# A change to a kernel

A Trainium2 kernel in raw Bass. Each change is traced through the code before it is run; then its result is given, and at the end why.

## The inputs

From the reference program:

~~~python
D_MODEL = 1024
BATCH = 1
SEQ = 512
DEPTH = 1
CHUNK = 64
EPS = 1e-6
ROPE_THETA = 10000.0
NEG_INF = -1e30
ATT_HEADS = 8
ATT_KV_HEADS = 2
ATT_HEAD_DIM = D_MODEL // ATT_HEADS
WINDOW = 128
WINDOW_CHUNKS = WINDOW // CHUNK
RET_HEADS = D_MODEL // 256
RET_QK_DIM = 256
RET_V_DIM = 512
PEER_HEADS = 8
N_KEYS = 128
N_EXPERTS = N_KEYS * N_KEYS
PEER_QUERY_DIM = 256
PEER_TOPK = 16
PEER_TOKEN_BLOCK = 128
PLE_DIM = 256
ATT_Q_W = ATT_HEADS * ATT_HEAD_DIM
ATT_KV_W = ATT_KV_HEADS * ATT_HEAD_DIM
RET_QK_W = RET_HEADS * RET_QK_DIM
RET_V_W = RET_HEADS * RET_V_DIM
IN_SPLITS = (ATT_Q_W, ATT_KV_W, ATT_KV_W, RET_QK_W, RET_QK_W, RET_V_W, RET_V_W, D_MODEL, D_MODEL)
IN_W = sum(IN_SPLITS)
kernel_name = "hybrid_swa_retention_peer_block"
_drawn_inputs = setup_inputs
def setup_inputs(seed: int = 0) -> dict:
    key = jax.random.key(seed)
    ks = jax.random.split(key, 20)
    f32 = jnp.float32
    nrm = lambda k, shape, scale: jax.random.normal(k, shape, f32) * scale
    gain = lambda k, shape: 1.0 + 0.02 * jax.random.normal(k, shape, f32)
    return {
        "x": nrm(ks[0], (BATCH, SEQ, D_MODEL), 1.0),
        "p": nrm(ks[1], (DEPTH, BATCH, SEQ, PLE_DIM), 1.0),
        "mix_norm": gain(ks[2], (DEPTH, D_MODEL)),
        "w_in": nrm(ks[3], (DEPTH, D_MODEL, IN_W), D_MODEL ** -0.5),
        "attn_sinks": nrm(ks[4], (DEPTH, ATT_HEADS), 1.0),
        "w_o_att": nrm(ks[5], (DEPTH, ATT_Q_W, D_MODEL), ATT_Q_W ** -0.5),
        "w_o_ret": nrm(ks[6], (DEPTH, RET_V_W, D_MODEL), RET_V_W ** -0.5),
        "w_out": nrm(ks[7], (DEPTH, D_MODEL, D_MODEL), D_MODEL ** -0.5),
        "ffn_norm": gain(ks[8], (DEPTH, D_MODEL)),
        "w_peer_query": nrm(ks[9], (DEPTH, D_MODEL, PEER_HEADS * PEER_QUERY_DIM), D_MODEL ** -0.5),
        "peer_sub_keys": nrm(ks[10], (DEPTH, 2, N_KEYS, PEER_QUERY_DIM // 2), (PEER_QUERY_DIM // 2) ** -0.5),
        "peer_down": nrm(ks[11], (DEPTH, N_EXPERTS, D_MODEL), D_MODEL ** -0.5),
        "peer_up": nrm(ks[12], (DEPTH, N_EXPERTS, D_MODEL), PEER_HEADS ** -0.5),
        "ple_norm": gain(ks[13], (DEPTH, D_MODEL)),
        "w_ple_gate": nrm(ks[14], (DEPTH, D_MODEL, D_MODEL), D_MODEL ** -0.5),
        "w_ple_proj": nrm(ks[15], (DEPTH, PLE_DIM, D_MODEL), PLE_DIM ** -0.5),
        "final_norm": gain(ks[16], (D_MODEL,)),
    }
def setup_inputs(seed=0):
    import zlib
    import numpy as np
    out = dict(_drawn_inputs(seed))
    spreads = {}
    factors = {'attn_sinks': 8.0, 'ple_norm': 38.508, 'final_norm': 8.173}
    for name, (base, spread) in spreads.items():
        noise = np.random.default_rng([zlib.crc32(name.encode()), seed]).standard_normal(out[name].shape)
        drawn = base * np.exp(spread * noise) if base else spread * noise
        out[name] = __import__('jax').numpy.asarray(drawn.astype(out[name].dtype))
    for name, factor in factors.items():
        out[name] = (out[name] * factor).astype(out[name].dtype)
    return out
~~~

## The kernel

This version passes the check below. Parts that the changes do not touch are left out, as marked.

~~~python
from contextlib import ExitStack
import numpy as np
import concourse.bass as bass
from concourse import mybir
F32 = mybir.dt.float32
F32R = mybir.dt.float32r
U32 = mybir.dt.uint32
ALU = mybir.AluOpType
ACT = mybir.ActivationFunctionType
AX_X = mybir.AxisListType.X
D, S, CHUNK, EPS = 1024, 512, 64, 1e-6
AH, AKV, ADH = 8, 2, 128
RH, RDK, RDV = 4, 256, 512
PH, NKEY, TOPK = 8, 128, 16
PLE = 256
NEG = -1e30
P = 128
KT = D // P
TT = S // P
# ... lines 20 to 26 left out
UW = 1024
RAW = 4
RING = 8
# ... lines 30 to 52 left out
UNITS = weight_units()
NU = len(UNITS)
UNIT = {k: n for n, k in enumerate(UNITS)}
DN0, UP0 = UNIT[("dn", 0)], UNIT[("up", 0)]
LEAD = 5
# ... lines 58 to 91 left out
for _k, _n in OUT.items():
# ... lines 93 to 97 left out
        _units = [LAST_UNIT[_k]]
    for _u in _units:
        USED_AT[_u] = _n
# ... lines 101 to 116 stand in the diff
        def sem(name):
            return ctx.enter_context(nc.semaphore(name))
        xT = sb("xT", [P, KT, S])
        raw = sb("raw", [P, RAW, UW])
        w_hi = sb("w_hi", [P, RING, UW], F32R)
        w_lo = sb("w_lo", [P, RING, UW], F32R)
        h_hi = sb("h_hi", [P, KT, S], F32R)
        h_lo = sb("h_lo", [P, KT, S], F32R)
        b_hi = sb("b_hi", [P, KT, S], F32R)
        b_lo = sb("b_lo", [P, KT, S], F32R)
        small = sb("small", [P, SMALL])
        ident, ones = small[:, 0:128], small[:, 128:256]
        iota = small[:, 256:384]
# ... lines 130 to 134 left out
        def cut(at, n):
            assert at + n <= SCRATCH, (at, n)
            return scr[:, at:at + n]
        def cut3(at, a, b):
            return cut(at, a * b).rearrange("p (a b) -> p a b", a=a)
        yacc = cut3(0, KT, S)
        tile2 = cut3(4096, 2, S)
        prod = cut(5120, S)
# ... lines 143 to 163 left out
        rope_a = cut3(13824, 2, S)
        mask = cut(12800, 1024).rearrange("p (t k) -> p t k", t=TT)
        k_swap, q_swap = cut3(9728, 2, S), cut3(11776, 2, S)
        smax, negmax, psum4, esink, rden = (misc[:, 48 + 4 * n:52 + 4 * n] for n in range(5))
        s12 = cut(5632, 4096).rearrange("p (m t k) -> p m t k", m=8, t=TT)
        taken = cut(11776, 1024).rearrange("p (t k) -> p t k", t=TT)
# ... lines 170 to 198 stand in the diff
        hi_done = sem("hi_done")
        lo_done = sem("lo_done")
        proj_done = sem("proj_done")
# ... lines 202 to 209 left out
        sq_ready, sq_used, ss_done = sem("sq_ready"), sem("sq_used"), sem("ss_done")
# ... lines 211 to 213 left out
        h_hi_ready, h_ready = sem("h_hi_ready"), sem("h_ready")
# ... lines 215 to 227 left out
        ks_done, s12_ready, s12_free = sem("ks_done"), sem("s12_ready"), sem("s12_free")
        top_ready, gexp_ready = sem("top_ready"), sem("gexp_ready")
        sel_ready, selT_done = sem("sel_ready"), sem("selT_done")
# ... lines 231 to 236 stand in the diff
        acts_landed = [sem("acts_landed0"), sem("acts_landed1")]
        wgt_ready, wgt_hi_ready, wgt_split = sem("wgt_ready"), sem("wgt_hi_ready"), sem("wgt_split")
        up_done, up_added = sem("up_done"), sem("up_added")
        p_hi_ready, p_split, pproj_ready = sem("p_hi_ready"), sem("p_split"), sem("pproj_ready")
# ... lines 241 to 244 left out
        w_rounds = w_d[0:NU // RAW * RAW].rearrange("(r s) p n -> s r p n", s=RAW)
        gate_quads = gate_d.rearrange("g p (i b n) -> b i p g n", b=2, n=JQ * TG)
        act_quads = act_d.rearrange("(i b a) p n -> b i p a n", b=2, a=2)
        gate_pairs = gate_d.rearrange("(i b) p n -> b i p n", b=2)
# ... lines 249 to 256 stand in the diff
            eng.wait_ge(proj_done, OUT[key] + 1)
        def wait_used(eng, u):
            kind, e = UNITS[u]
            if kind == "dn":
                eng.wait_ge(z_done, e + 1)
            elif kind == "up":
                eng.wait_ge(up_done, e + 1)
# ... lines 264 to 268 left out
        def _(sp):
            sp.dma_start(raw[:, 0, :], w_d[0]).then_inc(landed[0], 16)
            sp.dma_start(small[:, :], small_d).then_inc(small_landed, 16)
            for i in range(KT // 2):
                sp.dma_start(xT[:, 2 * i:2 * i + 2, :], xT_d[:, 2 * i:2 * i + 2, :]).then_inc(x_landed[i], 16)
            for s in range(1, RAW):
                sp.dma_start(raw[:, s, :], w_d[s]).then_inc(landed[s], 16)
# ... lines 276 to 279 left out
            for u in range(NU // RAW * RAW, NU):
                sp.wait_ge(lo_done, u - RAW + 1)
                sp.dma_start(raw[:, u % RAW, :], w_d[u]).then_inc(landed[u % RAW], 16)
            for k in range(KT):
                sp.wait_ge(final_ready, k + 1)
                sp.dma_start(out_d[:, k, :], final[:, k, :]).then_inc(stored, 16)
            sp.wait_ge(stored, 16 * KT)
        @block.gpsimd
        def _(pool):
# ... lines 289 to 301 stand in the diff
            tiles = [4]
            def upper(u, u_mod):
                s = u_mod % RAW
                sc.wait_ge(landed[s], 4 * (u - s) + 16)
                if isinstance(u, int) and u >= RING:
                    wait_used(sc, u - RING)
                nc.scalar.activation(w_hi[:, u_mod, :], raw[:, s, :], ACT.Copy).then_inc(hi_done, 1)
# ... lines 309 to 316 left out
            def to_tile(key, func):
                src = output(key)
# ... lines 319 to 326 left out
            def swap_halves(r, dst):
                z = tile2[:, (tiles[0] - 1) % 2, :]
                for half in range(2):
                    at = slice(64 * half, 64 * half + 64)
                    other = slice(64 - 64 * half, 128 - 64 * half)
                    sc.dma_start(dst[at, r % 2, :], z[other]).then_inc(swapped[r % 2], 16)
            def square(r, k):
# ... lines 334 to 337 left out
                dst = sq[:, k % 2, :] if k else ssum
                nc.scalar.activation(dst, xT[:, k, :], ACT.Square).then_inc(sq_ready, 1)
# ... lines 340 to 345 left out
            def norm_upper(r, k):
                sc.wait_ge(normed_ready, KT * r + k + 1)
                nc.scalar.activation(h_hi[:, k, :], normed[:, k % 2, :], ACT.Copy).then_inc(h_hi_ready, 1)
# ... lines 349 to 356 left out
            sc.dma_start(rope_r[:, :, :], rope_r_d).then_inc(rope_r_landed, 16)
            for i in range(2):
                sc.dma_start(decay[:, i, :], decay_d[i]).then_inc(decay_landed[i], 16)
# ... lines 360 to 363 left out
            def transposed_upper(i, cs):
                for c in cs:
                    sc.wait_ge(tr_done, 4 * i + c + 1)
                    nc.scalar.activation(b_hi[:, c, :], bank[:, 6 + c % 2, :], ACT.Copy).then_inc(b_hi_ready, 1)
            for i in range(RH):
                if i > 0:
# ... lines 370 to 373 left out
                    if i + 1 < RH:
                        sc.wait_ge(rs_ready, 4 * i)
                        sc.dma_start(decay[:, (i + 1) % 2, :], decay_d[i + 1]).then_inc(decay_landed[(i + 1) % 2], 16)
                for t in range(TT):
                    src = output(("rv", i, t))
                    if i > 0 and t == 0:
                        sc.wait_ge(y_done, TT * i)
                    nc.scalar.activation(r_v_hi[:, t, :], src, ACT.Copy).then_inc(rv_hi_ready, 1)
                    if i > 0 and t == 0:
                        transposed_upper(i - 1, (2, 3))
                for t in range(TT):
                    src = output(("rg", i, t))
                    nc.scalar.activation(r_g[:, t, :], src, ACT.Silu).then_inc(rg_ready, 1)
# ... lines 387 to 390 left out
            sc.dma_start(rope_a[:, :, :], rope_a_d).then_inc(rope_a_landed, 16)
# ... lines 392 to 394 left out
            for t in range(TT):
                src = output(("av", t))
                nc.scalar.activation(a_v[:, t, :], src[:, 0:AKV * ADH], ACT.Copy).then_inc(av_ready, 1)
# ... lines 398 to 402 left out
            sc.dma_start(mask, mask_d).then_inc(mask_landed, 16)
            for m in range(1, KT - 2):
                to_tile(("gr", m), ACT.Sigmoid)
            for i in range(AH + 4):
# ... lines 407 to 418 left out
                if 0 <= i - 3 < AH:
# ... lines 420 to 423 left out
                    nc.scalar.activation(a_pT.rearrange("p t b q -> p (t b q)"),
                                         bank[:, 5:7, :].rearrange("p a b -> p (a b)"), ACT.Copy).then_inc(pT_ready, 1)
                if 0 <= i - 4 < AH:
# ... lines 427 to 430 left out
                    nc.scalar.activation(b_hi[:, h, :], bank[:, 7, :], ACT.Copy).then_inc(b_hi_ready, 1)
            for m in range(1, KT):
                to_tile(("ga", m), ACT.Sigmoid)
            for m in range(KT):
                sc.wait_ge(yacc_ready, RH * KT + m + 1)
                nc.scalar.activation(h_hi[:, m, :], yacc[:, m, :], ACT.Copy).then_inc(h_hi_ready, 1)
                run_ahead(UNIT[("ga", KT - 1)] + 4 + m)
            for m in range(KT):
                run_ahead(UNIT[("out", m)] + 4)
# ... lines 440 to 445 stand in the diff
                    sc.wait_ge(s12_free, m - 7)
                nc.scalar.activation(s12[:, m % 8].rearrange("p t k -> p (t k)"), bank[:, 2 + m % 2, :],
                                     ACT.Copy).then_inc(s12_ready, 1)
# ... lines 449 to 458 left out
            sc.wait_ge(qp_ready, RAW_Q)
            for m in range(RAW_Q, 2 * PH):
                src = output(("pq", m))
                sc.wait_ge(ks_done, m - 1)
                nc.scalar.activation(tile2[:, m % 2, :], src, ACT.Copy).then_inc(qp_ready, 1)
# ... lines 464 to 468 left out
            def gelu(i, c):
                e = STEP * i + c
                u = DN0 + LEAD + e
                if isinstance(i, int) and i == 0:
                    upper(u, u % RING)
                else:
                    sc.wait_ge(z_done, e - (RING - LEAD - 1))
                    upper(u, (DN0 + LEAD + c) % RING)
# ... lines 477 to 483 stand in the diff
                        act_written[c // 2 % 2], 16)
            def stage_gates(j, q):
                b, t = q // (TG // 4), 4 * (q % (TG // 4))
                if t == 0 and not isinstance(j, int):
                    sc.wait_ge(gate_written[b], 16 * j)
                sc.wait_ge(oh_used, 16 * j + (q + 1))
                nc.scalar.activation(stage[:, b, :, t:t + 4].rearrange("p j t -> p t j"), scattered(q),
                                     ACT.Copy).then_inc(stage_ready, 1)
            def store_gates(j, b):
                sc.wait_ge(stage_ready, 16 * j + 8 * (b + 1))
                sc.dma_start(gate_pairs[b][j], stage[:, b].rearrange("p j t -> p (j t)")).then_inc(gate_written[b], 16)
            def gelu_turn(i):
                for c in range(STEP):
                    gelu(i, c)
            def read_back(i, b):
                sc.dma_start(gates[:, b].rearrange("p g j t -> p g (j t)"), gate_quads[b][i]).then_inc(gate_landed[b], 16)
                for par in range(2):
                    sc.wait_ge(act_written[par], 32 * i + 16 * (b + 1))
                sc.dma_start(acts[:, b].rearrange("p (a j) t -> p a (j t)", a=2), act_quads[b][i]).then_inc(acts_landed[b], 16)
            def gate_turn(j):
                for c in range(STEP):
                    stage_gates(j, 2 * c)
                    gelu(j + (FIRST_Z + 1), c)
                    stage_gates(j, 2 * c + 1)
                    if c == 1 and not isinstance(j, int):
                        store_gates(j - 1, 1)
# ... lines 510 to 535 stand in the diff
                    e = STEP * i + c
                    if isinstance(i, int):
                        upper(UP0 + LEAD + e, (UP0 + LEAD + e) % RING)
                    else:
                        sc.wait_ge(up_done, e - (RING - LEAD - 1))
                        upper(UP0 + LEAD + e, (UP0 + LEAD + c) % RING)
                    if not last or c + AHEAD < STEP:
                        weight_upper(e + AHEAD, (c + AHEAD) % STEP)
                    if not last and c % JQ == JQ - 1:
                        sc.wait_ge(wgt_ready, e + 1)
                        read_back(i + 1, c // JQ)
            for c in range(STEP):
                if c == STEP - 1:
                    for e in range(AHEAD):
                        weight_upper(e, e)
                gelu(NKEY // STEP - 1, c)
                if c == 2:
                    for b in range(2):
# ... lines 554 to 569 stand in the diff
                sc.wait_ge(up_added, k + 1)
                gained_upper(2, k, h_hi)
# ... lines 572 to 587 left out
        def _(pe):
            def mm3(out, a_hi, a_lo, c_hi, c_lo, first, last):
                nc.tensor.matmul(out, a_hi, c_hi, start=first, stop=False)
                nc.tensor.matmul(out, a_hi, c_lo, start=False, stop=False)
                return nc.tensor.matmul(out, a_lo, c_hi, start=False, stop=last)
# ... lines 593 to 646 left out
            def retention_out(i):
                pe.wait_ge(b_ready, 4 * (i + 1))
                for m in range(KT):
                    columns(("wor", i, m), b_hi, b_lo, kt=4, u=UNIT[("wor", 4 * i + m // 2)],
                            at=P * (m % 2), width=2 * P)
# ... lines 652 to 747 left out
            def key_scores(m):
                pe.wait_ge(qp_ready, m + 1)
                if m >= 2:
                    pe.wait_ge(s12_ready, m - 1)
# ... lines 752 to 755 left out
            for m in range(2 * PH):
                if m < RAW_Q:
                    columns(("pq", m), b_hi, b_lo, tiles=(u_ready, KT) if m == 0 else None,
# ... lines 759 to 764 stand in the diff
                    key_scores(m - 1)
            key_scores(2 * PH - 1)
            def down(i, c, halfway=None):
                e = STEP * i + c
                pe.wait_ge(lo_done, e + (DN0 + 1))
                if isinstance(i, int) and i == 0 and c < 2:
                    pe.wait_ge(proj_free[c], (OUT[("pp", 0)] + 1 - c) // 2)
                else:
                    pe.wait_ge(act_ready, e - 1)
                s = (DN0 + c) % RING
# ... lines 775 to 790 stand in the diff
                                               start=n == 1, stop=n == 2)
                ins.then_inc(oh_used, 1)
            def scatter_turn(j):
                for c in range(STEP):
                    down(j + (FIRST_Z + 1), c, halfway=lambda: scatter(j, 2 * c))
                    scatter(j, 2 * c + 1)
            down_turn(0)
            with pe.Fori(1, FIRST_Z) as i:
# ... lines 799 to 814 stand in the diff
                pe.wait_ge(wgt_split, e + 1)
# ... lines 816 to 826 stand in the diff
                    up(i, c)
            up_turn(0)
# ... lines 829 to 835 stand in the diff
                        width=4 * P)
            for m in range(KT):
                embed(m)
            for m in range(KT):
                columns(("pg", m), h_hi, h_lo, tiles=(u_ready, 2 * KT) if m == 0 else None,
# ... lines 841 to 846 left out
        def _(ve):
            steps = [0]
            tiles = [0]
            def step(ins):
                steps[0] += 1
                ins.then_inc(dve_step, 1)
                ve.wait_ge(dve_step, steps[0])
            counts = {}
            def mark(ins, signal):
                counts[signal.name] = counts.get(signal.name, 0) + 1
                ins.then_inc(signal, 1)
                ve.wait_ge(signal, counts[signal.name])
            tt, ts, stt = nc.vector.tensor_tensor, nc.vector.tensor_scalar, nc.vector.scalar_tensor_tensor
            def gained_lower(r, k, lo, hi):
                ve.wait_ge(u_hi_ready, KT * r + k + 1)
                stt(out=lo[:, k, :], in0=xT[:, k, :], scalar=gains[:, r, k:k + 1], in1=hi[:, k, :].bitcast(F32),
                    op0=ALU.mult, op1=ALU.subtract).then_inc(u_ready, 1)
            def add_square(r, k):
                if k > 0:
                    ve.wait_ge(sq_ready, KT * r + k + 1)
                    if k > 1:
                        ve.wait_ge(sq_used, (KT - 1) * r + k - 1)
                    tt(ssum, ssum, sq[:, k % 2, :], ALU.add).then_inc(sq_used, 1)
# ... lines 870 to 945 left out
            for i in range(RH):
# ... lines 947 to 959 left out
                for j in range(TT):
                    ve.wait_ge(rs_done, TT * i + j + 1)
                    n = S - P * j
                    at = slice(S_AT[j], S_AT[j] + n)
# ... lines 964 to 1040 left out
            def scaled_query(m):
                key = ("pq", m)
                wait_output(ve, key)
                if m >= 2:
# ... lines 1045 to 1102 stand in the diff
                return x[:, :, j, q // quads, c:c + 4].unsqueeze(3).to_broadcast([P, 2, 4, P])
# ... lines 1104 to 1155 stand in the diff
                add_square(2, m)
            norm_scale(2)
            for m in range(KT):
                key = ("pg", m)
                wait_output(ve, key)
                mark(tt(tile2[:, tiles[0] % 2, :], proj_bank(key), rrms, ALU.mult), scaled_ready)
# ... lines 1162 to 1168 stand in the diff
            for k in range(KT):
                stt(out=final[:, k, :], in0=xT[:, k, :], scalar=gains[:, 3, k:k + 1], in1=rrms,
                    op0=ALU.mult, op1=ALU.mult).then_inc(final_ready, 1)
def constants():
    f = np.float32
# ... lines 1174 to 1195 left out
def kernel(**inputs):
# ... lines 1197 to 1217 left out
    for n, (kind, i) in enumerate(UNITS):
# ... lines 1219 to 1223 left out
    sinks = np.broadcast_to(a["attn_sinks"][0], (P, AH))
    sub_keys = a["peer_sub_keys"][0].transpose(2, 0, 1).reshape(P, 2 * NKEY)
    small = np.ascontiguousarray(np.concatenate([fixed, gains, sinks, sub_keys], 1))
    nc = bacc.Bacc("TRN2", target_bir_lowering=False, num_devices=1, dynamic_dma_scratch_size=1024)
# ... lines 1228 to 1233 stand in the diff
    block_program(nc, *args)
    r = run_bass_kernel_spmd(nc, [arrays], core_ids=[0])
    return r.results[0]["outT"].transpose(2, 1, 0).reshape(1, S, D)
~~~

## The check

Each version is built for the chip and then run in the instruction-level simulator with its race detector on. The run must end, and the outputs must be finite and agree with the reference within bounds. A version can fail by a data race, a semaphore race, a deadlock, NaN or inf, wrong values, a read of memory that it has not written, or a refusal by the build. The simulator fills memory that was never written with NaN and refuses most reads of bytes that still belong to an earlier tile.

## Change 1, to the kernel above

~~~diff
--- before.py
+++ after.py
@@ -101,16 +101,43 @@
 S_AT = [sum(S - P * i for i in range(j)) for j in range(TT)]
 SMALL = 3 * P + 4 * KT + AH + 2 * NKEY
 SCRATCH = 15104
+TD = S - P
+TDT = TD // P
 TG = 32
-NTG = S // TG
+NTG = TD // TG
 JQ = 4
 STEP = 8
-FIRST_Z = 6
+FIRST_Z = 8
 AHEAD = 2
 RAW_Q = 4
-def block_program(nc, xT_d, w_d, small_d, rope_r_d, decay_d, rope_a_d, mask_d, pT_d, out_d):
+NPAIR = PH * TOPK
+U_SLOTS = 4
+V_SLOTS = 6
+DOTS_HEAD = TOPK
+PLAIN_HEADS = 4
+DOTS_EARLY = (PH - PLAIN_HEADS + 1) * DOTS_HEAD
+DOTS_TURN = 6
+DOTS_LATE = DOTS_EARLY + DOTS_TURN * (NTG // 2)
+DOT_QUADS = (1, 4, 6, 9, 11, 14)
+AXPY_LAG = 8
+def fetch_down_at(n):
+    if n < DOTS_EARLY:
+        return DN0 + 6 + 3 * n // 4
+    if n < DOTS_LATE:
+        j, r = divmod(n - DOTS_EARLY, DOTS_TURN)
+        return DN0 + STEP * (FIRST_Z + 1 + j) - 6 + 4 * r // 3
+    return DN0 + NKEY - 14 + n - DOTS_LATE
+def up_unit_of(n):
+    return 15 * n // 16
+FETCH_DOWN, FETCH_UP, ADD_UP_AT = {}, {}, {}
+for _n in range(NPAIR):
+    FETCH_DOWN.setdefault(fetch_down_at(_n), []).append(_n)
+    FETCH_UP.setdefault(UP0 + LEAD + up_unit_of(_n), []).append(_n)
+    ADD_UP_AT.setdefault(up_unit_of(_n) + AXPY_LAG, []).append(_n)
+def block_program(nc, xT_d, w_d, small_d, rope_r_d, decay_d, rope_a_d, mask_d, pT_d, down_d, up_d, out_d):
     gate_d = nc.dram_tensor("gate_scratch", (NTG, P, NKEY * TG), F32, kind="Internal").ap()
-    act_d = nc.dram_tensor("act_scratch", (NKEY // 2, P, 2 * S), F32, kind="Internal").ap()
+    act_d = nc.dram_tensor("act_scratch", (NKEY // 2, P, 2 * TD), F32, kind="Internal").ap()
+    x_d = nc.dram_tensor("x_scratch", (P, KT, S), F32, kind="Internal").ap()
     with ExitStack() as ctx:
         def sb(name, shape, dt=F32):
             return ctx.enter_context(nc.sbuf_tensor(name, shape, dt))
@@ -170,29 +197,35 @@
         cand = cut(0, 1024).rearrange("p (t k) -> p t k", t=TT)
         val = cut(9728, 1024).rearrange("p (t m k) -> p t m k", t=TT, m=2 * PH)
         idx = cut(10752, 1024).bitcast(U32).rearrange("p (t m k) -> p t m k", t=TT, m=2 * PH)
-        idxf = cut(5632, 1024).rearrange("p (t m k) -> p t m k", t=TT, m=2 * PH)
         top = cut(2048, 512).rearrange("p (t h k) -> p t h k", t=TT, h=PH)
         pos = cut(2560, 512).bitcast(U32).rearrange("p (t h k) -> p t h k", t=TT, h=PH)
-        posu = cut(3072, 512).bitcast(U32).rearrange("p (t h k) -> p t h k", t=TT, h=PH)
-        posf = cut(3584, 512).rearrange("p (t h k) -> p t h k", t=TT, h=PH)
-        pick = cut(0, 2048).rearrange("p (h k j) -> p h k j", h=PH, k=TOPK)
-        row_s = cut(6656, 512).rearrange("p (t n) -> p t n", t=TT)
-        col_s = cut(7168, 512).rearrange("p (t n) -> p t n", t=TT)
-        gate_s = cut(7680, 512).rearrange("p (t n) -> p t n", t=TT)
+        posu = cut(3072, 128).bitcast(U32).rearrange("p (t a k) -> p t a k", t=TT, a=2)
+        posf = cut(3200, 128).rearrange("p (t a k) -> p t a k", t=TT, a=2)
+        idxf = cut(3328, 128).rearrange("p (t a k) -> p t a k", t=TT, a=2)
+        sel_s = cut(1024, 1024).rearrange("p (a t n) -> p a t n", a=2, t=TT)
+        gate_s = cut(3584, 512).rearrange("p (t n) -> p t n", t=TT)
+        expert_of = cut(14592, NPAIR).bitcast(U32)
+        dots, gate_sparse, act_sparse = cut(14720, NPAIR), cut(14848, NPAIR), cut(14976, NPAIR)
+        u_ring = xT.rearrange("p k t -> p (k t)").rearrange("p (r n) -> p r n", r=U_SLOTS)
+        v_ring = cut3(6912, V_SLOTS, D)
+        def v_slot(n):
+            return v_ring[:, n % V_SLOTS, :]
         gsum = misc[:, 72:104]
         stage = cut(0, 8192).rearrange("p (b j t) -> p b j t", b=2, t=TG)
-        gate_hi = b_lo[:, 7, :]
-        gate_lo = cut3(8192, TT, P)
+        gate_hi = b_lo[:, 7, 0:TD]
+        gate_lo = cut3(8192, TDT, P)
+        keysT = cut3(8704, 2, TD)
         onehots = [b[:, 0:6, :].rearrange("p a n -> p (a n)").rearrange("p (b n q k) -> p b n q k", b=2, q=4, n=3)
                    for b in (b_hi, b_lo)]
         def onehot(q, x, n):
             return onehots[q // 2 % 2][:, q % 2, n, x, :]
-        act = cut3(13056, 4, S)
-        gates = cut(0, 4096).rearrange("p (b g j t) -> p b g j t", b=2, g=NTG, j=JQ)
-        acts = cut(4096, 4096).rearrange("p (b j t) -> p b j t", b=2, j=JQ)
-        wgt = cut3(8192, 2, S)
+        act = cut3(13056, 4, TD)
+        gates = cut(0, 8 * TD).rearrange("p (b g j t) -> p b g j t", b=2, g=NTG, j=JQ)
+        acts = cut(8 * TD, 8 * TD).rearrange("p (b j t) -> p b j t", b=2, j=JQ)
+        wgt = cut3(16 * TD, 2, TD)
         pT = cut3(10240, 2, S)
-        pproj = cut3(0, KT, S)
+        y_tok = cut3(0, TT, D)
+        pproj = [cut(at, S) for at in (*range(5632, 8704, S), *range(9728, 10752, S))]
         final = cut3(0, KT, S)
         bank = ctx.enter_context(nc.psum_tensor("bank", [P, 8, 512], F32))
         landed = [sem(f"landed{i}") for i in range(RAW)]
@@ -231,6 +264,13 @@
         oh_compared, oh_ready, oh_used = sem("oh_compared"), sem("oh_ready"), sem("oh_used")
         stage_ready = sem("stage_ready")
         gate_written = [sem("gate_written0"), sem("gate_written1")]
+        x_spilled, x_back = sem("x_spilled"), sem("x_back")
+        htok_done, expert_ready, dot_done = sem("htok_done"), sem("expert_ready"), sem("dot_done")
+        u_landed = [sem(f"u_landed{i}") for i in range(U_SLOTS)]
+        v_landed = [sem(f"v_landed{i}") for i in range(V_SLOTS)]
+        keysT_ready, dots_gelu, act_sparse_ready = sem("keysT_ready"), sem("dots_gelu"), sem("act_sparse_ready")
+        axpy_done, up_tile_done = sem("axpy_done"), sem("up_tile_done")
+        y_act_ready, y_dve_ready, yT_done = sem("y_act_ready"), sem("y_dve_ready"), sem("yT_done")
         z_done, act_ready = sem("z_done"), sem("act_ready")
         act_written = [sem("act_written0"), sem("act_written1")]
         gate_landed = [sem("gate_landed0"), sem("gate_landed1")]
@@ -249,8 +289,14 @@
         act_pairs = act_d.rearrange("(i a) p n -> a i p n", a=STEP // 2)
         def scattered(q):
             return bank[:, 2 + q % 2, :].rearrange("p (t j) -> p t j", t=4)
-        keys_T = bank[:, 4:6, :].rearrange("p n (i b c) -> p n i b c", i=NTG // 2, b=2)
-        gates_T = bank[:, 6:8, :].rearrange("p n (i b c) -> p n i b c", i=NTG // 2, b=2)
+        keys_T = keysT.rearrange("p n (i b c) -> p n i b c", i=NTG // 2, b=2)
+        gates_T = bank[:, 6:8, 0:TD].rearrange("p n (i b c) -> p n i b c", i=NTG // 2, b=2)
+        iota_p = bank[:, 6, TD:S]
+        pick = bank[:, 7, :].rearrange("p (a k j) -> p a k j", a=2, k=TOPK)
+        h_tok = bank[:, 4:6, :].rearrange("p b n -> p (b n)")
+        y_sparse = bank[:, 4:6, :].rearrange("p b n -> p (b n)")
+        UP_BANKS = ((6, 7), (2, 3), (0, 1))
+        YT_BANKS = (6, 7, 2, 3, 4, 5, 6, 7)
         def proj_bank(key):
             return bank[:, OUT[key] % 2, :]
         def wait_output(eng, key):
@@ -289,13 +335,36 @@
             def lower(s):
                 return nc.gpsimd.tensor_tensor(w_lo[:, s, :], raw[:, s % RAW, :], w_hi[:, s, :].bitcast(F32),
                                                ALU.subtract)
-            with pool.Fori(0, NU // RING) as r:
+            first = min(FETCH_DOWN) // RING
+            with pool.Fori(0, first) as r:
                 for s in range(RING):
                     pool.wait_ge(hi_done, RING * r + (s + 1))
                     lower(s).then_inc(lo_done, 1)
-            for u in range(NU // RING * RING, NU):
+            for u in range(first * RING, NU):
                 pool.wait_ge(hi_done, u + 1)
                 lower(u % RING).then_inc(lo_done, 1)
+                for n in FETCH_DOWN.get(u, ()):
+                    if n == 0:
+                        pool.wait_ge(x_spilled, 16)
+                        pool.wait_ge(sq_ready, 2 * KT)
+                        pool.wait_ge(h_ready, 3 * KT)
+                    if n % TOPK == 0:
+                        pool.wait_ge(expert_ready, n // TOPK + 1)
+                    if n >= U_SLOTS:
+                        pool.wait_ge(dot_done, n - U_SLOTS + 1)
+                    pool.indirect_dma_start(u_ring[:, n % U_SLOTS, :], None, down_d,
+                                            bass.IndirectOffsetOnAxis(ap=expert_of[:, n:n + 1], axis=0)
+                                            ).then_inc(u_landed[n % U_SLOTS], 16)
+                for n in FETCH_UP.get(u, ()):
+                    if n == 0:
+                        for b in range(2):
+                            pool.wait_ge(gate_written[b], 16 * (NTG // 2))
+                        pool.wait_ge(p_split, 2)
+                    if n >= V_SLOTS:
+                        pool.wait_ge(axpy_done, n - V_SLOTS + 1)
+                    pool.indirect_dma_start(v_slot(n), None, up_d,
+                                            bass.IndirectOffsetOnAxis(ap=expert_of[:, n:n + 1], axis=0)
+                                            ).then_inc(v_landed[n % V_SLOTS], 16)
         @block.scalar
         def _(sc):
             ahead = [0]
@@ -440,6 +509,7 @@
                 sc.wait_ge(x_ready, m + 1)
                 gained_upper(1, m, b_hi)
                 square(1, m)
+            sc.dma_start(x_d, xT[:, :, :]).then_inc(x_spilled, 16)
             def key_scores(m):
                 sc.wait_ge(ks_done, m + 1)
                 if m >= 8:
@@ -477,7 +547,7 @@
                 sc.wait_ge(z_done, e + 1)
                 if c % 2 == 0 and not (isinstance(i, int) and STEP * i + c < 4):
                     sc.wait_ge(act_written[c // 2 % 2], 32 * i + 16 * (c // 4))
-                nc.scalar.activation(act[:, c % 4, :], bank[:, c % 2, :], ACT.Gelu_apprx_tanh).then_inc(act_ready, 1)
+                nc.scalar.activation(act[:, c % 4, :], bank[:, c % 2, 0:TD], ACT.Gelu_apprx_tanh).then_inc(act_ready, 1)
                 if c % 2 == 1:
                     sc.wait_ge(act_ready, e + 1)
                     sc.dma_start(act_pairs[c // 2][i], act[:, c % 4 - 1:c % 4 + 1, :].rearrange("p a t -> p (a t)")).then_inc(
@@ -510,26 +580,32 @@
                     if c == 5:
                         store_gates(j, 0)
             gelu_turn(0)
-            gelu_turn(1)
+            with sc.Fori(1, FIRST_Z - 1) as i:
+                gelu_turn(i)
             sc.wait_ge(top_ready, 1)
             nc.scalar.activation(gate_s.rearrange("p t n -> p (t n)"), gate_s.rearrange("p t n -> p (t n)"),
                                  ACT.Exp).then_inc(gexp_ready, 1)
-            with sc.Fori(2, FIRST_Z + 1) as i:
-                gelu_turn(i)
+            gelu_turn(FIRST_Z - 1)
+            for c in range(STEP):
+                gelu(FIRST_Z, c)
+                if c == 1:
+                    sc.wait_ge(selT_done, 1)
+                    for n in range(2):
+                        nc.scalar.activation(keysT[:, n, :], bank[:, 2 + n, 0:TD], ACT.Copy).then_inc(keysT_ready, 1)
             gate_turn(0)
             sc.dma_start(pT[:, :, :], pT_d).then_inc(p_landed, 16)
             with sc.Fori(1, NTG // 2) as j:
                 gate_turn(j)
             store_gates(NTG // 2 - 1, 1)
             sc.wait_ge(p_landed, 16)
-            sc.wait_ge(oh_used, S // 4)
+            sc.wait_ge(oh_used, TD // 4)
             for k in range(2):
                 nc.scalar.activation(b_hi[:, 6 + k, :], pT[:, k, :], ACT.Copy).then_inc(p_hi_ready, 1)
             def weight_upper(e, c):
                 sc.wait_ge(wgt_ready, e + 1)
                 if not isinstance(e, int) or e >= 4:
                     sc.wait_ge(up_done, e - 3)
-                nc.scalar.activation(b_hi[:, c % 4, :], wgt[:, c % 2, :], ACT.Copy).then_inc(wgt_hi_ready, 1)
+                nc.scalar.activation(b_hi[:, c % 4, 0:TD], wgt[:, c % 2, :], ACT.Copy).then_inc(wgt_hi_ready, 1)
             def up_turn(i):
                 last = isinstance(i, int) and i > 0
                 for c in range(STEP):
@@ -554,16 +630,28 @@
                         sc.wait_ge(gate_written[b], 16 * (NTG // 2))
                     read_back(0, 0)
                     read_back(0, 1)
+            sc.wait_ge(dot_done, NPAIR)
+            nc.scalar.activation(dots, dots, ACT.Gelu_apprx_tanh).then_inc(dots_gelu, 1)
             up_turn(0)
+            sc.dma_start(xT[:, :, :], x_d).then_inc(x_back, 16)
             with sc.Fori(1, NKEY // STEP - 1) as i:
                 up_turn(i)
             up_turn(NKEY // STEP - 1)
             ahead[0] = UP0 + NKEY + LEAD
+            def evict(t, b, at):
+                nc.scalar.activation(y_tok[:, t, at], bank[:, b, :], ACT.Copy).then_inc(y_act_ready, 1)
+            sc.wait_ge(wgt_ready, NKEY)
+            sc.wait_ge(axpy_done, NPAIR)
+            evict(TDT, 4, slice(0, 512))
+            for t in range(TDT):
+                if t < TDT - 1:
+                    sc.wait_ge(up_tile_done, t + 1)
+                else:
+                    sc.wait_ge(up_done, NKEY)
+                evict(t, UP_BANKS[t][0], slice(0, 512))
             def embed(m):
                 src = output(("pp", m))
-                if m == 0:
-                    sc.wait_ge(wgt_ready, NKEY)
-                nc.scalar.activation(pproj[:, m, :], src, ACT.Copy).then_inc(pproj_ready, 1)
+                nc.scalar.activation(pproj[m], src, ACT.Copy).then_inc(pproj_ready, 1)
                 sc.wait_ge(pproj_ready, m + 1)
                 sc.sem_inc(free_of(("pp", m)), 1)
             for k in range(KT):
@@ -759,6 +847,12 @@
                             spread_at=1 if m == 1 else None)
                 else:
                     columns(("pq", m), h_hi, h_lo, tiles=(h_ready, 2 * KT) if m == RAW_Q else None)
+                if m == RAW_Q:
+                    for k in range(KT):
+                        for n, h in enumerate((h_hi, h_lo)):
+                            ins = nc.tensor.matmul(h_tok[:, P * k:P * k + P], h[:, k, TD:S].bitcast(F32), ident,
+                                                   start=n == 0, stop=n == 1)
+                    ins.then_inc(htok_done, 1)
                 if m == 0:
                     add_up(1)
                 else:
@@ -775,16 +869,18 @@
                 for k in range(KT):
                     if k == KT // 2 and halfway is not None:
                         halfway()
-                    ins = mm3(bank[:, c % 2, :], w_hi[:, s, P * k:P * k + P], w_lo[:, s, P * k:P * k + P],
-                              h_hi[:, k, :], h_lo[:, k, :], k == 0, k == KT - 1)
+                    ins = mm3(bank[:, c % 2, 0:TD], w_hi[:, s, P * k:P * k + P], w_lo[:, s, P * k:P * k + P],
+                              h_hi[:, k, 0:TD], h_lo[:, k, 0:TD], k == 0, k == KT - 1)
                 ins.then_inc(z_done, 1)
             def down_turn(i):
                 for c in range(STEP):
                     down(i, c)
             def scatter(j, q):
                 pe.wait_ge(oh_ready, 16 * j + (q + 1))
-                if not (isinstance(j, int) and q < 2):
+                if not (isinstance(j, int) and 16 * j + q < 2):
                     pe.wait_ge(stage_ready, 16 * j + (q - 1))
+                else:
+                    pe.wait_ge(keysT_ready, 2)
                 for x in range(4):
                     for n in (1, 2):
                         ins = nc.tensor.matmul(scattered(q)[:, x, :], onehot(q, x, 0), onehot(q, x, n),
@@ -799,16 +895,17 @@
                 down_turn(i)
             pe.wait_ge(s12_ready, 2 * PH)
             pe.wait_ge(sel_ready, 1)
-            for n, src in enumerate((row_s, col_s, gate_hi.bitcast(F32).rearrange("p (t n) -> p t n", t=TT), gate_lo)):
-                for t in range(TT):
-                    ins = nc.tensor.transpose(bank[:, 4 + n, P * t:P * t + P], src[:, t, :], ident)
+            for b, src in ((2, sel_s[:, 0]), (3, sel_s[:, 1]),
+                           (6, gate_hi.bitcast(F32).rearrange("p (t n) -> p t n", t=TDT)), (7, gate_lo)):
+                for t in range(TDT):
+                    ins = nc.tensor.transpose(bank[:, b, P * t:P * t + P], src[:, t, :], ident)
             ins.then_inc(selT_done, 1)
             down_turn(FIRST_Z)
             scatter_turn(0)
             with pe.Fori(1, NTG // 2) as j:
                 scatter_turn(j)
             down_turn(NKEY // STEP - 1)
-            pe.wait_ge(stage_ready, S // 4)
+            pe.wait_ge(stage_ready, TD // 4)
             def up(i, c):
                 e = STEP * i + c
                 pe.wait_ge(lo_done, e + (UP0 + 1))
@@ -816,11 +913,15 @@
                 first = isinstance(i, int) and i == 0 and c == 0
                 last = isinstance(i, int) and i > 0 and c == STEP - 1
                 s = (UP0 + c) % RING
-                for m in [*range(2, KT), 0, 1]:
-                    if first and m == 0:
-                        pe.wait_ge(act_ready, NKEY)
-                    ins = mm3(bank[:, m, :], w_hi[:, s, P * m:P * m + P], w_lo[:, s, P * m:P * m + P],
-                              b_hi[:, c % 4, :], b_lo[:, c % 4, :], first, last)
+                for t in range(TDT):
+                    a = slice(P * t, P * t + P)
+                    for n, b in enumerate(UP_BANKS[t]):
+                        if first and b == 0:
+                            pe.wait_ge(act_ready, NKEY)
+                        ins = mm3(bank[:, b, :], b_hi[:, c % 4, a], b_lo[:, c % 4, a],
+                                  w_hi[:, s, 512 * n:512 * n + 512], w_lo[:, s, 512 * n:512 * n + 512], first, last)
+                    if last and t < TDT - 1:
+                        ins.then_inc(up_tile_done, 1)
                 ins.then_inc(up_done, 1)
             def up_turn(i):
                 for c in range(STEP):
@@ -829,7 +930,14 @@
             with pe.Fori(1, NKEY // STEP - 1) as i:
                 up_turn(i)
             up_turn(NKEY // STEP - 1)
-            pe.wait_ge(up_added, 2)
+            pe.wait_ge(y_act_ready, TT)
+            pe.wait_ge(y_dve_ready, TT)
+            for k in range(KT):
+                if k >= 6:
+                    pe.wait_ge(up_added, k - 5)
+                for t in range(TT):
+                    ins = nc.tensor.transpose(bank[:, YT_BANKS[k], P * t:P * t + P], y_tok[:, t, P * k:P * k + P], ident)
+                ins.then_inc(yT_done, 1)
             pe.wait_ge(p_split, 2)
             def embed(m):
                 columns(("pp", m), b_hi[:, 6:8], b_lo[:, 4:6], kt=2, u=UNIT[("pp", m // 4)], at=P * (m % 4),
@@ -1045,58 +1153,85 @@
                     ve.wait_ge(ks_done, m - 1)
                 mark(tt(tile2[:, m % 2, :], proj_bank(key), rrms, ALU.mult), qp_ready)
                 ve.sem_inc(free_of(key), 1)
+            step(nc.vector.tensor_copy(iota_p, iota))
             norm_scale(1)
             scaled_query(0)
             norm(1, {2: lambda: scaled_query(1), 6: lambda: scaled_query(2)})
             scaled_query(RAW_Q - 1)
-            def together(instructions):
+            done = [0]
+            def dot():
+                n = done[0]
+                done[0] += 1
+                if n == 0:
+                    ve.wait_ge(htok_done, 1)
+                ve.wait_ge(u_landed[n % U_SLOTS], 16 * (n // U_SLOTS + 1))
+                row = u_ring[:, n % U_SLOTS, :]
+                stt(out=row, in0=row, scalar=1.0, in1=h_tok, op0=ALU.mult, op1=ALU.mult,
+                    accum_out=dots[:, n:n + 1]).then_inc(dot_done, 1)
+            def together(instructions, more=False):
                 for ins in instructions:
                     steps[0] += 1
                     ins().then_inc(dve_step, 1)
+                if more:
+                    dot()
                 ve.wait_ge(dve_step, steps[0])
-            def best(lists):
+            def best(lists, more=False):
                 def each(f):
-                    together([lambda a=a: f(*a) for a in lists])
+                    together([lambda a=a: f(*a) for a in lists], more)
                 each(lambda src, rest, v, p: nc.vector.max(v[:, 0:8], src))
                 each(lambda src, rest, v, p: nc.vector.max_index(p[:, 0:8], v[:, 0:8], src))
                 each(lambda src, rest, v, p: nc.vector.match_replace(rest, v[:, 0:8], src, LOWEST))
                 each(lambda src, rest, v, p: nc.vector.max(v[:, 8:16], rest))
                 each(lambda src, rest, v, p: nc.vector.max_index(p[:, 8:16], v[:, 8:16], rest))
+            def decode(h):
+                together([lambda: ts(posu[:, :, 0, :], pos[:, :, h, :], 4, None, ALU.logical_shift_right),
+                          lambda: ts(posu[:, :, 1, :], pos[:, :, h, :], TOPK - 1, None, ALU.bitwise_and),
+                          lambda: nc.vector.tensor_copy(idxf, idx[:, :, 2 * h:2 * h + 2, :])])
+                step(nc.vector.tensor_copy(posf, posu))
+                at = slice(TOPK * h, TOPK * h + TOPK)
+                for t in (TT - 1, *range(TDT)):
+                    step(tt(pick, posf[:, t].unsqueeze(3).to_broadcast([P, 2, TOPK, TOPK]),
+                            iota_p[:, 0:TOPK].unsqueeze(1).unsqueeze(1).to_broadcast([P, 2, TOPK, TOPK]), ALU.is_equal))
+                    step(tt(pick, pick, idxf[:, t].unsqueeze(2).to_broadcast([P, 2, TOPK, TOPK]), ALU.mult))
+                    step(nc.vector.tensor_reduce(sel_s[:, :, t, at], pick, AX_X, ALU.add))
+                    if t == TT - 1:
+                        mark(stt(out=expert_of[:, at], in0=sel_s[:, 0, t, at], scalar=float(NKEY), in1=sel_s[:, 1, t, at],
+                                 op0=ALU.mult, op1=ALU.add), expert_ready)
             for m in range(2 * PH):
+                if m >= 2 * PLAIN_HEADS and m % 2 == 0:
+                    decode(m - 2 * PLAIN_HEADS)
+                    if m < 2 * PH - 2:
+                        decode(m - 2 * PLAIN_HEADS + 1)
                 ve.wait_ge(s12_ready, m + 1)
-                best([(s12[:, m % 8, t, :], taken[:, t, 0:P], val[:, t, m, :], idx[:, t, m, :]) for t in range(TT)])
+                best([(s12[:, m % 8, t, :], taken[:, t, 0:P], val[:, t, m, :], idx[:, t, m, :]) for t in range(TT)],
+                     m >= 2 * PLAIN_HEADS)
                 ve.sem_inc(s12_free, 1)
                 if m % 2 == 1:
                     h = m // 2
                     together([lambda t=t: tt(cand[:, t, :].rearrange("p (a b) -> p a b", a=TOPK),
                                              val[:, t, m - 1, :].unsqueeze(2).to_broadcast([P, TOPK, TOPK]),
                                              val[:, t, m, :].unsqueeze(1).to_broadcast([P, TOPK, TOPK]), ALU.add)
-                              for t in range(TT)])
-                    best([(cand[:, t, :], taken[:, t, :], top[:, t, h, :], pos[:, t, h, :]) for t in range(TT)])
+                              for t in range(TT)], h >= PLAIN_HEADS)
+                    best([(cand[:, t, :], taken[:, t, :], top[:, t, h, :], pos[:, t, h, :]) for t in range(TT)],
+                         h >= PLAIN_HEADS)
+            decode(PH - 1)
+            def next_dots(n):
+                for _ in range(n):
+                    dot()
             g4 = gate_s.rearrange("p t (h k) -> p (t h) k", h=PH)
             top3 = top.rearrange("p t h k -> p (t h) k")
-            ve.wait_ge(s12_ready, 2 * PH)
             mark(tt(g4, top3, top3[:, :, 0:1].to_broadcast([P, TT * PH, TOPK]), ALU.subtract), top_ready)
-            step(nc.vector.tensor_copy(idxf, idx))
+            next_dots(DOTS_HEAD)
             ve.wait_ge(gexp_ready, 1)
             step(nc.vector.tensor_reduce(gsum, g4, AX_X, ALU.add))
             step(nc.vector.reciprocal(gsum, gsum))
             step(tt(g4, g4, gsum.unsqueeze(2).to_broadcast([P, TT * PH, TOPK]), ALU.mult))
-            for half, dst in ((0, row_s), (1, col_s)):
-                if half == 0:
-                    step(ts(posu, pos, 4, None, ALU.logical_shift_right))
-                else:
-                    step(ts(posu, pos, TOPK - 1, None, ALU.bitwise_and))
-                step(nc.vector.tensor_copy(posf, posu))
-                for t in range(TT):
-                    step(tt(pick, posf[:, t].unsqueeze(3).to_broadcast([P, PH, TOPK, TOPK]),
-                            iota[:, 0:TOPK].unsqueeze(1).unsqueeze(1).to_broadcast([P, PH, TOPK, TOPK]), ALU.is_equal))
-                    step(tt(pick, pick, idxf[:, t, half::2, :].unsqueeze(2).to_broadcast([P, PH, TOPK, TOPK]), ALU.mult))
-                    step(nc.vector.tensor_reduce(dst[:, t].rearrange("p (h k) -> p h k", h=PH), pick, AX_X, ALU.add))
-            step(nc.vector.tensor_copy(gate_hi, gate_s.rearrange("p t n -> p (t n)")))
-            mark(tt(gate_lo.rearrange("p t n -> p (t n)"), gate_s.rearrange("p t n -> p (t n)"), gate_hi.bitcast(F32),
-                    ALU.subtract), sel_ready)
+            step(nc.vector.tensor_copy(gate_hi, gate_s[:, 0:TDT].rearrange("p t n -> p (t n)")))
+            step(nc.vector.tensor_copy(gate_sparse, gate_s[:, TDT, :]))
+            mark(tt(gate_lo.rearrange("p t n -> p (t n)"), gate_s[:, 0:TDT].rearrange("p t n -> p (t n)"),
+                    gate_hi.bitcast(F32), ALU.subtract), sel_ready)
             ve.wait_ge(selT_done, 1)
+            ve.wait_ge(keysT_ready, 2)
             quads = TG // 4
             def four(x, j, q):
                 c = 4 * (q % quads)
@@ -1104,52 +1239,74 @@
             def compare(j, q):
                 if not (isinstance(j, int) and 16 * j + q < 4):
                     ve.wait_ge(oh_used, 16 * j + (q - 3))
-                tt(onehot(q, slice(0, 4), slice(0, 3, 2)), iota.unsqueeze(1).unsqueeze(1).to_broadcast([P, 2, 4, P]),
+                tt(onehot(q, slice(0, 4), slice(0, 3, 2)), iota_p.unsqueeze(1).unsqueeze(1).to_broadcast([P, 2, 4, P]),
                    four(keys_T, j, q), ALU.is_equal).then_inc(oh_compared, 1)
             def times_gate(j, q):
                 ve.wait_ge(oh_compared, 16 * j + (q + 1))
                 col = onehot(q, slice(0, 4), 2).bitcast(F32).unsqueeze(1).to_broadcast([P, 2, 4, P])
                 tt(onehot(q, slice(0, 4), slice(1, 3)), col, four(gates_T, j, q), ALU.mult).then_inc(oh_ready, 1)
             def one_hots(j):
-                last = isinstance(j, int) and j > 0
+                last = j == NTG // 2 - 1
                 for q in range(2 * quads):
                     if q + 1 < 2 * quads:
                         compare(j, q + 1)
                     elif not last:
                         compare(j + 1, 0)
                     times_gate(j, q)
+                    if q in DOT_QUADS:
+                        dot()
             compare(0, 0)
-            one_hots(0)
-            with ve.Fori(1, NTG // 2 - 1) as j:
+            for j in range(NTG // 2):
                 one_hots(j)
-            one_hots(NTG // 2 - 1)
-            ve.wait_ge(oh_used, S // 4)
+            ve.wait_ge(oh_used, TD // 4)
             for k in range(2):
                 ve.wait_ge(p_hi_ready, k + 1)
                 mark(tt(b_lo[:, 4 + k, :], pT[:, k, :], b_hi[:, 6 + k, :].bitcast(F32), ALU.subtract), p_split)
-            def weigh(i, c):
+            next_dots(NPAIR - DOTS_LATE)
+            ve.wait_ge(dots_gelu, 1)
+            mark(tt(act_sparse, dots, gate_sparse, ALU.mult), act_sparse_ready)
+            def axpy(n):
+                ve.wait_ge(v_landed[n % V_SLOTS], 16 * (n // V_SLOTS + 1))
+                a = act_sparse[:, n:n + 1]
+                if n == 0:
+                    ins = ts(y_sparse, v_slot(n), a, None, ALU.mult)
+                else:
+                    ve.wait_ge(axpy_done, n)
+                    ins = stt(out=y_sparse, in0=v_slot(n), scalar=a, in1=y_sparse, op0=ALU.mult, op1=ALU.add)
+                ins.then_inc(axpy_done, 1)
+            def weigh(e):
+                i, c = divmod(e, STEP)
                 b = c // JQ
+                if e >= 2:
+                    ve.wait_ge(wgt_split, e - 1)
                 if c % JQ == 0:
                     ve.wait_ge(gate_landed[b], 16 * i + 16)
                     ve.wait_ge(acts_landed[b], 16 * i + 16)
                 tt(wgt[:, c % 2, :].rearrange("p (g t) -> p g t", g=NTG),
                    acts[:, b, c % JQ, :].rearrange("p (g t) -> p g t", g=NTG),
                    gates[:, b, :, c % JQ, :], ALU.mult).then_inc(wgt_ready, 1)
-                ve.wait_ge(wgt_hi_ready, STEP * i + (c + 1))
-                tt(b_lo[:, c % 4, :], wgt[:, c % 2, :], b_hi[:, c % 4, :].bitcast(F32),
+                for n in ADD_UP_AT.get(e, ()):
+                    axpy(n)
+                ve.wait_ge(wgt_hi_ready, e + 1)
+                tt(b_lo[:, c % 4, 0:TD], wgt[:, c % 2, :], b_hi[:, c % 4, 0:TD].bitcast(F32),
                    ALU.subtract).then_inc(wgt_split, 1)
-            def weigh_turn(i):
-                for c in range(STEP):
-                    if not (isinstance(i, int) and c < 2):
-                        ve.wait_ge(wgt_split, STEP * i + (c - 1))
-                    weigh(i, c)
-            weigh_turn(0)
-            with ve.Fori(1, NKEY // STEP) as i:
-                weigh_turn(i)
-            ve.wait_ge(up_done, NKEY)
+            for e in range(NKEY):
+                weigh(e)
+            def evict(t, b, at):
+                nc.vector.tensor_copy(y_tok[:, t, at], bank[:, b, :]).then_inc(y_dve_ready, 1)
+            ve.wait_ge(axpy_done, NPAIR)
+            evict(TDT, 5, slice(512, 1024))
+            for t in range(TDT):
+                if t < TDT - 1:
+                    ve.wait_ge(up_tile_done, t + 1)
+                else:
+                    ve.wait_ge(up_done, NKEY)
+                evict(t, UP_BANKS[t][1], slice(512, 1024))
+            ve.wait_ge(x_back, 16)
             for m in range(KT + 2):
                 if m < KT:
-                    tt(xT[:, m, :], bank[:, m, :], xT[:, m, :], ALU.add).then_inc(up_added, 1)
+                    ve.wait_ge(yT_done, m + 1)
+                    tt(xT[:, m, :], bank[:, YT_BANKS[m], :], xT[:, m, :], ALU.add).then_inc(up_added, 1)
                 if m > 1:
                     gained_lower(2, m - 2, h_lo, h_hi)
             for m in range(KT):
@@ -1162,7 +1319,7 @@
                 ve.sem_inc(free_of(key), 1)
                 z = next_tile()
                 ve.wait_ge(pproj_ready, m + 1)
-                step(tt(prod, z, pproj[:, m, :], ALU.mult))
+                step(tt(prod, z, pproj[m], ALU.mult))
                 mark(tt(xT[:, m, :], xT[:, m, :], prod, ALU.add), x_ready)
                 add_square(3, m)
             norm_scale(3)
@@ -1228,6 +1385,7 @@
     arrays = {
         "x_cols": to_columns(a["x"][0], KT), "weights": weights, "small_in": small, "rope_r": rope_r,
         "decay": decay, "rope_a": rope_a, "mask": mask, "p_cols": to_columns(a["p"][0, 0], 2),
+        "peer_down": np.ascontiguousarray(a["peer_down"][0]), "peer_up": np.ascontiguousarray(a["peer_up"][0]),
     }
     args = [nc.dram_tensor(k, v.shape, F32, kind="ExternalInput").ap() for k, v in arrays.items()]
     args.append(nc.dram_tensor("outT", (P, KT, S), F32, kind="ExternalOutput").ap())
~~~

### Trace

1. Hunks in order.
- Constants: TD=384, TDT=3, NTG=12, FIRST_Z=8, NPAIR=128, 4 u slots, 6 v slots, and the fetch tables keyed by weight unit. New DRAM scratch `x_scratch`; `act_scratch` shrinks.
- Views: `sel_s`, `posu`, `idxf`, `gate_s`, `expert_of`, `dots`, `gate_sparse` and `act_sparse` are placed. `u_ring` lies on xT, `v_ring` at 6912, `keysT` at 8704, `y_tok` at 0. `pproj` becomes a list.
- Semaphores: x_spilled, x_back, htok_done, expert_ready, dot_done, u/v_landed, keysT_ready, axpy_done, yT_done and others.
- PSUM: `iota_p` in bank 6, `pick` in bank 7, `h_tok` and `y_sparse` in banks 4 and 5.
- Pool: lowering interleaved with indirect fetches.
- Scalar: xT spill, turn split, keysT copies, restore, evictions.
- PE: `h_tok` matmuls, 384-column down, scatter guard, selector transposes, token-major up, final transposes.
- Vector: dots inside top-k and one-hots, `decode`, `axpy`, evictions. Host: two more inputs.

2. Scratch in words: `v_ring` is 6912 to 13056 and `act` is 13056 to 14592. Then `expert_of` to 14720, `dots` to 14848, `gate_sparse` to 14976 and `act_sparse` to 15104, equal to SCRATCH. `gates` takes 0 to 3072, `acts` 3072 to 6144, `wgt` 6144 to 6912. The live groups are disjoint.

3. Does any Vector instruction take two PSUM tensors, of which the PSUM page says the second reads as zeros? `compare` uses `iota_p` (PSUM) and `keysT` (SBUF). `times_gate` has b_hi/b_lo and bank 6/7. `pick` works with `posf`, then `idxf`, both SBUF. `dot` has the u row and `h_tok`; `axpy` has the v row and `y_sparse`. One each.

4. Is xT still read when `u_ring` overwrites it? Fetch 0 waits `x_spilled` 16, `sq_ready` 2*KT and `h_ready` 3*KT: the spill, the squares and the normalisation. Restore comes after `dot_done` NPAIR. These lines order the reuse.

5. `v_ring` covers `stage` from 6912 to 8192, `gate_lo`, `keysT` and `pT`. Up fetch 0 waits `gate_written[b]` 96 (6 stores of 16 each) and `p_split` 2, which follows every one-hot on Vector. Closed.

6. Number of dots on Vector. For m=8..15, `best` has five `each` calls: 8*5=40. The four odd m add 1+5 each: 24. Sum 64, then `next_dots(16)` gives 80. `one_hots` runs 6 times with 6 dots: 116. `next_dots(NPAIR - DOTS_LATE)` adds 12, giving 128. Counts agree with DOTS_EARLY=80 and DOTS_LATE=116.

7. Start of the dots. Fetch 0 is at unit DN0+6, whose upper half comes from Scalar's gelu e=1, after all key scores. Scalar's last key score waits `s12_free` 8, reached after m=7, before any dot. `decode(0)` and `decode(1)` run at m=8, so `expert_ready` leads. No cycle here.

8. Does `top_ready` depend on a turn behind it? It needs dots 0..63; fetch 63 is at 6+3*63//4=53. Scalar gets through e=55 (unit 60) first. Raw unit 60 needs units through 56 lowered; fetch 67 at 56 waits dot_done 64, reached. Fetch 68 at 57 waits 65, after `top_ready`. Dot 79 needs unit 65, e=60, in turn 7, which Scalar enters after the Exp. It moves.

9. First gate turn, j=0. Fetches 80..85 are at units 66, 67, 68, 70, 71, 72. Fetch 84 at 71 waits dot_done 81, dot 80 at q=1, which needs `keysT_ready` only. `down(9,0)` needs unit 72, then lowered. Fetch 85 at 72 waits dot 81 at q=4; compare(0,5) there needs oh_used 2, that is scatter(0,1), which follows unit 72. Passes.

10. Middle of the pattern: 86@74 waits dot 82 (q=6, oh_used 4, scatter 3, unit 73). 87@75 waits dot 83 (q=9, oh_used 7, scatter 6, halfway through unit 75). 88@76 waits dot 84 (oh_used 9, scatter 8, unit 76). 89@78 waits dot 85 (q=14, oh_used 12, scatter 11, unit 77). 90@79 waits dot 86 (oh_used 15, scatter 14, unit 79). Each resolves with zero or one unit to spare, and the pattern repeats every 8 units.

11. The last gate turn, j=5, covers e=112..119. Late fetches use `return DN0 + NKEY - 14 + n - DOTS_LATE`: n=116 at 114, 117 at 115, 118 at 116, 119 at 117, 120 at 118. Fetch 119 waits dot_done 116, dot 115 at q=14, which needs scatter 11 after unit 117: fine.

12. Fetch 120. Pool does `lower` of DN0+118, raising lo_done to DN0+119, then `pool.wait_ge(dot_done, n - U_SLOTS + 1)` is 117. Dot index 116 is the first one of `next_dots(NPAIR - DOTS_LATE)`, because `one_hots(5)` ended at dot 115. Ahead of it Vector has `ve.wait_ge(oh_used, TD // 4)`, value 96, and the two p_hi_ready waits.

13. Who gives oh_used 96? `scatter(5, 15)`, the last of 6*16. In `scatter_turn(5)`, c=7 runs `down(14, 7, halfway=...)` first; e=119, and `pe.wait_ge(lo_done, e + (DN0 + 1))` needs DN0+120. That increment is Pool's lower of DN0+119, next in its program after fetch 120. Even scatter(5,14) sits inside this down.

14. Could another path raise either count? `lo_done` is incremented only by Pool's `lower`; dot_done only by `dot()`; oh_used only by `scatter`. Pool waits dot 116, Vector waits scatter(5,15), PE waits unit 119, and Pool must produce unit 119. In turn j=4, the similarly placed fetch 114@111 waited dot 110 in the next `one_hots`, q=1, needing only scatter 14; no such `one_hots` follows j=5. Scalar also needs `oh_used` 96 for `p_hi_ready`, behind the same cycle.

15. Remaining places. The up phase sends tokens to banks 6/7, 2/3, 0/1, and `axpy` stays in 4/5. The final transposes at k=6 and 7 wait up_added 1 and 2 before reusing banks 6 and 7. `pproj` skips 8704 to 9728; the reason stands in left-out lines. Which bank the norm sums use, beside `iota_p`, is also left out.

16. Weighing: memory reuse closes on the printed lines. The cycle of step 14 is independent of timing, since all four waits are fixed values, and it occurs before any output. The forecast is a hang late in the down phase, with lo_done at DN0+119, dot_done at 116 and oh_used at most 94. The leftover doubt is the unseen bank of the norm sums, which might give an earlier race.

Verdict before the run: it deadlocks (chance of passing: 4 in 100).

### Result

The version deadlocked.

~~~text
DeadlockException: Deadlock detected!
simulate(): machine quiescent with 6 timeline(s) still parked — deadlock:
  Core 0: PL waits for DVE, DVE waits for PE, PE waits for PL.
  The program has branches, so an instruction said to be still to come may never run.
  Core 0: PL is stuck at I-883 (RegisterMove, just before kernel.py:355): dot_done (Sem179) is 116 and must be >= 117. DVE I-13212 (TensorScalarPtr, kernel.py:1169) would add 1, but comes 5 instructions after I-13205, where DVE is stuck; 11 more instructions would add to it.
  Core 0: DVE is stuck at I-13205 (EventSemaphore, just before kernel.py:1264): oh_used (Sem171) is 94 and must be >= 96. PE I-8832 (Matmult, kernel.py:886) adds 1 on each pass of its loop, and PE is stuck in that loop at I-9183; 15 more instructions would add to it.
  Core 0: PE is stuck at I-9183 (RegisterAlu, just before kernel.py:678): lo_done (Sem105) is 243 and must be >= 244. PL I-886 (TensorTensor, kernel.py:336) would add 1, but comes 2 instructions after I-883, where PL is stuck; 146 more instructions would add to it.
  Core 0: SP is stuck at I-14402 (FusedRegOps, just before kernel.py:325): lo_done (Sem105) is 243 and must be >= 244. PL I-886 (TensorTensor, kernel.py:336) would add 1, but comes 2 instructions after I-883, where PL is stuck; 146 more instructions would add to it.
  Core 0: ACT is stuck at I-3332 (Activation, kernel.py:377): landed3 (Sem103) is 976 and must be >= 992. SP I-97 (DMACopy, kernel.py:325) adds 16 on each pass of its loop, and SP is stuck in that loop at I-14402.
~~~

## Trying a fix

Step 14 found it: Pool's fetch 120 waits dot_done 117, Vector oh_used 96, PE lo_done 244. Fetch 120 must follow unit DN0+120. The same slip: Vector's `dots_gelu` wait precedes `weigh(0)`, while Scalar's `weight_upper(0, 0)` needs `wgt_ready` 1 before producing `dots_gelu`.

~~~diff
--- before.py
+++ after.py
@@ -127,5 +127,5 @@
         j, r = divmod(n - DOTS_EARLY, DOTS_TURN)
         return DN0 + STEP * (FIRST_Z + 1 + j) - 6 + 4 * r // 3
-    return DN0 + NKEY - 14 + n - DOTS_LATE
+    return DN0 + NKEY - 12 + n - DOTS_LATE
 def up_unit_of(n):
     return 15 * n // 16
@@ -1264,7 +1264,8 @@
                 mark(tt(b_lo[:, 4 + k, :], pT[:, k, :], b_hi[:, 6 + k, :].bitcast(F32), ALU.subtract), p_split)
             next_dots(NPAIR - DOTS_LATE)
-            ve.wait_ge(dots_gelu, 1)
-            mark(tt(act_sparse, dots, gate_sparse, ALU.mult), act_sparse_ready)
             def axpy(n):
+                if n == 0:
+                    ve.wait_ge(dots_gelu, 1)
+                    mark(tt(act_sparse, dots, gate_sparse, ALU.mult), act_sparse_ready)
                 ve.wait_ge(v_landed[n % V_SLOTS], 16 * (n // V_SLOTS + 1))
                 a = act_sparse[:, n:n + 1]
~~~

Fetch 120 now follows lo_done DN0+121, which admits unit 119 on PE and raw unit DN0+124, which Scalar needs before `p_hi_ready`. The last fetch falls at DN0+127. The product forms at `axpy(0)` in `weigh(8)`, so weights 0 and 1 free Scalar to reach `dots_gelu`. The margin at fetch 120 is zero units. The up phase, evictions and final norms have not yet run, and their left-out lines may still hide a race. Chance of passing: 77 in 100.

The patched version passed the check.

The run confirms both hunks together; neither was tested alone, and nothing was run on a chip. The patch cures the fault, delaying each of the twelve late fetches by two units. "Fetch 120 must follow unit DN0+120" holds because dot 116 stands behind the `p_hi_ready` waits, for which Scalar first needs raw unit DN0+124; the `oh_used` wait alone asks only that fetch 120 follow unit DN0+119. SP's wait for raw unit DN0+124 stands in left-out lines; the message shows SP waiting for `lo_done` 244 while Scalar waits for raw unit DN0+123, one unit earlier, which agrees. The second ring could also be opened on Scalar, by issuing the dots' Gelu before `weight_upper(0, 0)` at `c == STEP - 1`.

## Why change 1 failed

The rule comes from the code and the message: each engine runs its own stream in order, so waits that form a ring never end. The second ring follows by reading; no run shows it alone. Before the change, Pool's printed lowering waited only for `hi_done`, and Vector had no `dots_gelu` wait before `weigh`, so neither ring existed. A chip would hang too (not run): the Trainium skill's page on debugging hangs names unsatisfiable semaphore waits as a cause.

The trace in hindsight. The forecast was right and by the true cause; steps 11 to 13 decided it. One false count: step 16 says "all four waits are fixed values", but the ring of step 14 has three, on dot_done, oh_used and lo_done. The counts in steps 6 and 8 to 11 recompute as written. The trace never examined the `dots_gelu` wait against `weight_upper(0, 0)`, so the second ring was missed. Step 15 left the bank of the norm sums to unprinted lines; the patched version kept those lines and passed, so that doubt did not come true.

To carry over. When slot-limited fetches are interleaved into a stream that also feeds another engine, follow the consumer that frees each fetch's slot through every wait now ahead of it, above all the first such consumer after a loop ends. After finding one ring, test the remaining moved waits for another.
